# A change to a kernel

A Trainium2 kernel in Tile. Each change is traced through the code before it is run; then its result is given, and at the end why.

## The inputs

From the reference program:

~~~python
D_MODEL = 2048
BATCH = 1
SEQ = 256
DEPTH = 1
CHUNK = 64
PLE_DIM = 256
MIX_WIDTH = D_MODEL
SSM_WIDTH = MIX_WIDTH // 2
SSM_GROUP = 16
SSM_GROUPS = SSM_WIDTH // SSM_GROUP
SSM_STATE = 64
SB_WIDTH = MIX_WIDTH - SSM_WIDTH
SB_HEAD_DIM = 128
SB_HEADS = SB_WIDTH // SB_HEAD_DIM
Q_BLOCK = 128
D_FF = ((8 * D_MODEL // 3 + 255) // 256) * 256
EPS = 1e-6
DT_MIN = 1e-3
DT_MAX = 1e-1
LAMBDA_RE_MAX = -1e-4
kernel_name = "hybrid_s5_stickbreaking_macaron_layer"
_drawn_inputs = setup_inputs
def setup_inputs(seed: int = 0) -> dict:
    key = jax.random.key(seed)
    ks = iter(jax.random.split(key, 40))
    D, F = D_MODEL, D_FF
    G, H, P = SSM_GROUPS, SSM_GROUP, SSM_STATE
    def nrm(shape, scale):
        return scale * jax.random.normal(next(ks), shape, jnp.float32)
    def gain(n):
        return 1.0 + nrm((DEPTH, n), 0.02)
    n_idx = jnp.arange(P, dtype=jnp.float32)
    return {
        "x": nrm((BATCH, SEQ, D), 1.0),
        "p": nrm((DEPTH, BATCH, SEQ, PLE_DIM), 1.0),
        "ffn1_norm": gain(D),
        "ffn1_w_gate": nrm((DEPTH, D, F), D ** -0.5),
        "ffn1_w_up": nrm((DEPTH, D, F), D ** -0.5),
        "ffn1_w_down": nrm((DEPTH, F, D), F ** -0.5),
        "mix_norm": gain(D),
        "w_in": nrm((DEPTH, D, SSM_WIDTH + 3 * SB_WIDTH), D ** -0.5),
        "ssm_lambda_re": -0.5 + nrm((DEPTH, G, P), 0.01),
        "ssm_lambda_im": math.pi * jnp.broadcast_to(n_idx, (DEPTH, G, P)) + nrm((DEPTH, G, P), 0.01),
        "ssm_b_re": nrm((DEPTH, G, P, H), (2 * H) ** -0.5),
        "ssm_b_im": nrm((DEPTH, G, P, H), (2 * H) ** -0.5),
        "ssm_c_re": nrm((DEPTH, G, H, P), (2 * P) ** -0.5),
        "ssm_c_im": nrm((DEPTH, G, H, P), (2 * P) ** -0.5),
        "ssm_log_dt": jax.random.uniform(next(ks), (DEPTH, G), jnp.float32, math.log(DT_MIN), math.log(DT_MAX)),
        "ssm_d": nrm((DEPTH, SSM_WIDTH), 1.0),
        "ssm_w_glu": nrm((DEPTH, SSM_WIDTH, SSM_WIDTH), SSM_WIDTH ** -0.5),
        "ssm_b_glu": nrm((DEPTH, SSM_WIDTH), 0.01),
        "q_norm": gain(SB_HEAD_DIM),
        "k_norm": gain(SB_HEAD_DIM),
        "out_norm_ssm": gain(SSM_WIDTH),
        "out_norm_sb": gain(SB_WIDTH),
        "w_out": nrm((DEPTH, MIX_WIDTH, D), MIX_WIDTH ** -0.5),
        "ffn2_norm": gain(D),
        "ffn2_w_gate": nrm((DEPTH, D, F), D ** -0.5),
        "ffn2_w_up": nrm((DEPTH, D, F), D ** -0.5),
        "ffn2_w_down": nrm((DEPTH, F, D), F ** -0.5),
        "ple_norm": gain(D),
        "w_ple_gate": nrm((DEPTH, D, D), D ** -0.5),
        "w_ple_proj": nrm((DEPTH, PLE_DIM, D), PLE_DIM ** -0.5),
        "ple_post_norm": gain(D),
    }
def setup_inputs(seed=0):
    import zlib
    import numpy as np
    out = dict(_drawn_inputs(seed))
    spreads = {}
    factors = {'ffn1_norm': 7.188,
     'mix_norm': 4.053,
     'ssm_lambda_re': 200.0,
     'ssm_b_re': 3.282,
     'ssm_b_im': 3.354,
     'ssm_c_re': 3.289,
     'ssm_c_im': 3.296,
     'ssm_b_glu': 64.0,
     'q_norm': 8.0,
     'k_norm': 8.0,
     'out_norm_ssm': 58.72,
     'out_norm_sb': 51.536,
     'ffn2_norm': 24.95,
     'ple_norm': 64.0,
     'ple_post_norm': 200.0}
    for name, (base, spread) in spreads.items():
        noise = np.random.default_rng([zlib.crc32(name.encode()), seed]).standard_normal(out[name].shape)
        drawn = base * np.exp(spread * noise) if base else spread * noise
        out[name] = jnp.asarray(drawn.astype(out[name].dtype))
    for name, factor in factors.items():
        out[name] = (out[name] * factor).astype(out[name].dtype)
    return out
~~~

## The kernel

This version passes the check below. Parts that the changes do not touch are left out, as marked.

~~~python
import math
from contextlib import ExitStack, contextmanager
import concourse.bass as bass
import concourse.tile as tile
from concourse import mybir
from concourse._compat import with_exitstack
from concourse.masks import make_identity
F32 = mybir.dt.float32
F32R = mybir.dt.float32r
I32 = mybir.dt.int32
AF = mybir.ActivationFunctionType
ALU = mybir.AluOpType
AX = mybir.AxisListType
P = 128
# ... lines 15 to 23 left out
NB = 512
# ... lines 25 to 28 left out
def layer_kernel(ctx: ExitStack, tc: tile.TileContext, a: dict, shapes: dict, out: bass.AP):
    nc = tc.nc
    _, T, D = shapes["x"]
    F = shapes["ffn1_w_gate"][2]
    SW = shapes["ssm_d"][1]
# ... lines 34 to 38 left out
    TT = T // P
# ... lines 40 to 47 left out
    wp = ctx.enter_context(tc.tile_pool(name="wts", bufs=4))
    actp = ctx.enter_context(tc.tile_pool(name="act", bufs=1))
    comp = ctx.enter_context(tc.tile_pool(name="com", bufs=1))
    dramp = ctx.enter_context(tc.tile_pool(name="scratch", bufs=1, space=bass.MemoryType.DRAM))
    accp = ctx.enter_context(tc.tile_pool(name="acc", bufs=4, space=bass.MemoryType.PSUM))
    auxp = ctx.enter_context(tc.tile_pool(name="aux", bufs=2, space=bass.MemoryType.PSUM))
    count = [0]
    def uid(s):
        count[0] += 1
        return f"{s}_{count[0]}"
    def get(pool, tag, width=1024, bufs=1):
        return pool.tile([P, width], F32, tag=tag, name=uid(tag), bufs=bufs)
    def com(tag):
        return get(comp, tag, *{"sg": (1024, 1), "h": (1024, 2), "sq": (NB, 1), "mid": (2048, 1)}[tag])
    def phase(name):
        return tc.tile_pool(name=name, bufs=1, reuse_waits="tile")
    def aux(s="aux"):
        return auxp.tile([P, 1024], F32, tag="aux", name=uid(s))
    def acc(s="acc"):
        return accp.tile([P, NB], F32, tag="acc", name=uid(s))
    def small(n=8):
        return smp.tile([P, 8], F32, tag="sm", name=uid("sm"))[:, :n]
    def halves(kind):
        return [
            actp.tile([P, 4, T], F32R, tag=kind + s, name=uid(kind + s), bufs={"n": 4, "h": 2}[kind])
            for s in ("hi", "lo")
        ]
# ... lines 75 to 78 left out
    def step():
        for g in list(beside):
            if next(g, beside) is beside:
                beside.remove(g)
    def finish(g):
        for _ in g:
            pass
    def put_off(steps, fn, *args):
        def g():
            for _ in range(steps):
                yield
            fn(*args)
        return start(g())
# ... lines 92 to 101 left out
        nc.scalar.activation(tri_r, u, AF.Copy, scale=-1.0)
        nc.scalar.activation(late_r, u, AF.Copy, scale=-(2.0 ** 100))
        nc.scalar.copy(ident_r, ident)
        nc.scalar.activation(all_r, ones, AF.Copy, scale=-1.0)
    xt = [[], []]
    def place_x():
        for t in range(TT):
            x = wp.tile([P, ND, NB], F32, tag="raw", name=uid("x"), bufs=5)
            xt[t][:] = [x[:, n, :] for n in range(ND)]
    def fetch_x(rows):
        place_x()
        for n in range(ND):
            for t in range(TT):
                nc.gpsimd.dma_start(xt[t][n], rows[t * P : (t + 1) * P, n * NB : (n + 1) * NB])
# ... lines 116 to 120 left out
    def load_turned(n):
        turned = com("h" if n != 2 else "sg")
        (nc.scalar if n == 1 else nc.sync).dma_start(
            turned, a["turned"][:, NCOL + 4 * n * T : NCOL + (4 * n + 4) * T]
        )
        return turned
    widths = [KD] * 4 + [NH] * 4 + [1] * 2
    NCOL = sum(widths)
    gains = cpool.tile([P, NCOL + T], F32, name="gains")
    nc.scalar.dma_start(gains, a["turned"][:, : NCOL + T])
    def col(name, k, n=1):
        c0 = sum(widths[: COLUMNS.index(name)])
        return gains[:, c0 + k : c0 + k + n]
    def split(hi, lo, src, scale=None, pinned=False):
        if scale is None:
            copy = nc.scalar.copy(hi, src)
            if pinned:
                pin(copy)
            rest = nc.vector.tensor_tensor(out=lo, in0=src, in1=hi.bitcast(F32), op=ALU.subtract)
            return copy.ins, rest.ins
        else:
            split_each(hi.unsqueeze(1), lo.unsqueeze(1), src.unsqueeze(1), [scale])
    def split_each(hi, lo, src, scales):
        for j, scale in enumerate(scales):
            nc.scalar.activation(hi[:, j], src[:, j], AF.Copy, scale=scale)
        for j, scale in enumerate(scales):
            nc.vector.scalar_tensor_tensor(
                out=lo[:, j], in0=src[:, j], scalar=scale, in1=hi[:, j].bitcast(F32),
                op0=ALU.mult, op1=ALU.subtract,
# ... lines 150 to 162 left out
    def turn_blocks(mid, src, t, k0, nk):
        nc.vector.transpose(
            mid[:, :, t, k0 : k0 + nk, :].rearrange("p q f b -> p f q b"),
            src.rearrange("p (f q b) -> p f q b", f=nk, q=4),
        )
    def turn_quarters(out, mid, steps):
        def g():
            for _ in range(steps):
                yield
            for i in range(4):
                for q in range(4):
                    nc.sync.dma_start(
                        out[32 * q : 32 * q + 32].rearrange("p (t i w) -> p t i w", t=TT, i=4)[:, :, i],
                        mid[32 * i : 32 * i + 32, q].rearrange("p t f b -> p t (f b)"),
# ... lines 177 to 183 left out
    def warm_up(n):
        ps = aux()
        for _ in range(n):
            pin(nc.tensor.matmul(ps[:, :P], lhsT=ones, rhs=ones, start=True, stop=True))
    def quarter(w, kb, n0):
        return w[n0 // NB, kb].rearrange("p (j n) -> p j n", n=NB)
    def first_quarters(w, xn):
        rest = com("h")
        raws = [wp.tile([P, 4, NB], F32, tag="raw", name=uid("raw"), bufs=5) for _ in range(2)]
        src = [quarter(w, i, 0) for i in range(2)]
        for j in range(2):
            nc.sync.dma_start(raws[0][:, j, :], src[0][:, j, :])
        nc.scalar.dma_start(rest[:, : 3 * T], a["turned"][:, NCOL + T : NCOL + 4 * T])
        nc.sync.dma_start(raws[0][:, 2:, :], src[0][:, 2:, :])
        second = xn.laid(1)
        for j in range(0, 4, 2):
            nc.sync.dma_start(raws[1][:, j : j + 2, :], src[1][:, j : j + 2, :])
        part = halves("n")
        parts = [[wp.tile([P, 2, NB], F32R, tag=s, name=uid(s)) for s in ("whi", "wlo")] for _ in range(2)]
        for j in range(4):
            xj = rest[:, (j - 1) * T : j * T] if j else gains[:, NCOL:]
            xhi, xlo = (u[:, j, :] for u in part)
            whi, wlo = (u[:, j % 2, :] for u in parts[j // 2])
            gain = col(xn.gain, j)
            if j:
                pin(nc.scalar.activation(xhi, xj, AF.Copy, scale=gain))
            else:
                pin(nc.vector.tensor_scalar(xhi, xj, gain, None, op0=ALU.mult))
            pin(nc.scalar.copy(whi, raws[0][:, j, :]))
            pin(nc.vector.scalar_tensor_tensor(
                out=xlo, in0=xj, scalar=gain, in1=xhi.bitcast(F32), op0=ALU.mult, op1=ALU.subtract
            ))
            pin(nc.vector.tensor_tensor(out=wlo, in0=raws[0][:, j, :], in1=whi.bitcast(F32), op=ALU.subtract))
        xn.parts[0] = part
        xn.parted(1, second.rearrange("p (j s) -> p j s", j=4))
        return [(h, *parts[h]) for h in range(2)], weight_split(raws[1], 4)
    ring = [None, 0]
    def weight_pair():
        extra, i = ring
        ring[1] += 1
        pool, tags = (extra, ("shi", "slo")) if extra and i % 7 % 2 else (wp, ("whi", "wlo"))
        return [
            pool.tile([P, 2, NB], F32R, tag=s, name=uid(s), bufs=3 if pool is extra else None) for s in tags
        ]
    @contextmanager
    def sums_phase(name):
        with phase(name) as pool:
            yield pool
            ring[0] = None
    def weight_split(raw, nk, own=None):
        for h in range(nk // 2):
            if own:
                hi, lo = (own.tile([P, 2, NB], F32R, name=uid(s)) for s in ("whi", "wlo"))
            else:
                hi, lo = weight_pair()
            split(hi, lo, raw[:, 2 * h : 2 * h + 2, :])
            yield h, hi, lo
    def weight_halves(w, k0, nk, n0, own=None):
# ... lines 242 to 259 stand in the diff
            part = act(k0 // 4)
            quarter = first[k0 // 4] if k0 // 4 < len(first) else weight_halves(w, k0, min(4, nkt - k0), n0)
            for half in list(quarter):
                k = k0 + 2 * half[0]
                gemm_half(ps, (part, half), range(TT), k == 0, k + 2 == nkt)
                if first and half[0] == 0 and k0 + 4 < nkt:
                    act(k0 // 4 + 1)
                step()
        return ps
    def gemm_pair(act, ws, nkt):
        ps = [[acc(), acc()] for _ in ws]
        last = nkt // 4 - 1
        for ks in (range(last - 1), (last - 1,), (last,)):
            for (w, n0), banks in zip(ws, ps):
                for k in ks:
                    part = act(k)
                    for half in list(weight_halves(w, 4 * k, 4, n0)):
                        gemm_half(banks, (part, half), range(TT), k + half[0] == 0, k == last and half[0] == 1)
                        step()
                if last in ks:
                    yield banks
    def gemm_resident(act, w, n0, nkt, own, own_k, parts=1):
        halves = []
        for k0 in range(0, nkt, 4):
            part = act(k0 // 4)
            for half in weight_halves(w, k0, min(4, nkt - k0), n0, own=own if k0 < own_k else None):
                halves.append((part, half))
        for t in range(TT):
            n = parts if t == TT - 1 else 1
            for c in range(n):
                ps = acc()[:, : NB // n]
                for i, half in enumerate(halves):
                    gemm_half({t: ps}, half, (t,), i == 0, i == len(halves) - 1, slice(c * NB // n, (c + 1) * NB // n))
                yield ps
    class Normed:
        def __init__(self, gain, laid=None, kinds="nnnn", late=1):
            self.early = ND - late
            self.kinds = kinds
            self.gain = gain
            self.laid = laid
            self.parts = {}
            self.mid = None
            self.ss = [small(ND) for _ in range(TT)]
            self.r = None
        def block(self, n):
            if self.laid:
                ps = self.laid(n)
            elif n < self.early:
                if n % 2 == 0 or self.mid is None:
                    self.mid = com("mid")
                mid = self.mid[:, n % 2 * 1024 : n % 2 * 1024 + 1024].rearrange(
                    "p (q t f b) -> p q t f b", q=4, t=TT, b=32
                )
                out = com("h")
                for t in range(TT):
                    turn_blocks(mid, xt[t][n], t, 0, 4)
                soon = n >= ND - 2
                turn_quarters(out, mid, 4 if soon else 6)
                put_off(9 if soon else 11, self.parted, n, by_tile(out, 4))
                put_off(1, self.squares, n)
                return
            else:
                ps = aux()
                for t in range(TT):
                    for j in range(4):
                        pin(nc.tensor.transpose(
                            ps[:, j * T + t * P : j * T + (t + 1) * P], xt[t][n][:, j * P : (j + 1) * P], ident
                        ))
            self.parted(n, ps.rearrange("p (j s) -> p j s", j=4))
            if not self.laid:
                put_off(1, self.squares, n)
        def parted(self, n, turned):
            hi, lo = halves(self.kinds[n])
            views = (hi, lo) if len(turned.shape) == 3 else (in_32(u) for u in (hi, lo))
            split_each(*views, turned, [col(self.gain, 4 * n + j) for j in range(4)])
            self.parts[n] = (hi, lo)
        def squares(self, n):
            for t in range(TT):
                pin(nc.scalar.activation(com("sq"), xt[t][n], AF.Square, accum_out=self.ss[t][:, n : n + 1]))
            if n == ND - 1:
                s = small(TT)
                for t in range(TT):
                    nc.vector.tensor_reduce(out=s[:, t : t + 1], in_=self.ss[t], axis=AX.X, op=ALU.add)
                self.r = rsqrt_mean(s, D, TT)
        def __call__(self, k):
            if k not in self.parts:
                self.block(k)
# ... lines 347 to 355 stand in the diff
        )
        if pinned:
            pin(added)
        return u.rearrange("p j n -> p (j n)").rearrange("p (j x b) -> p j x b", j=4, b=32)
    def sum_forms(pool, u, kind="n"):
        sums = pool.tile([P, 2, NB], F32, tag="sum", name=uid("rows"), bufs=2)
        s = sums.rearrange("p j n -> p (j n)").rearrange("p (z j x b) -> p z j x b", z=4, j=2, b=32)
        (a11, a21), (a12, a22) = ([u[:, k : k + 2, 4 * t : 4 * t + 4] for t in range(TT)] for k in (0, 2))
        for z, (x, y, op) in enumerate((
            (a21, a22, ALU.subtract), (s[:, 0], a11, ALU.subtract),
            (a11, a21, ALU.subtract), (a12, s[:, 1], ALU.add),
        )):
            nc.vector.tensor_tensor(out=s[:, z], in0=x, in1=y, op=op)
        both = halves(kind)
        split(*both, sums.rearrange("p j n -> p (j n)").rearrange("p (z t) -> p z t", z=4))
        return both
    class Seven:
        def __init__(self, act, sums, ws, pool, turns):
            self.act, self.sums, self.ws, self.pool, self.turns = act, sums, ws, pool, turns
            self.banks = {}
            self.begun = set()
        def bank(self, z):
            if z not in self.banks:
                if z in (1, 2, 4, 5):
                    self.banks[z] = acc()
                else:
                    double = aux()
                    for i, zz in enumerate((6, 7) if z in (6, 7) else (3, 8)):
                        self.banks[zz] = double[:, i * NB : (i + 1) * NB]
                    self.banks[6.7 if z in (6, 7) else 3.8] = double
            return self.banks[z]
        def begin(self, z):
            fresh = z not in self.begun
            self.begun.add(z)
            return fresh
        def product(self, z, left, src, final):
            self.multiply(z, left, self.prepare(src), final)
        def prepare(self, src):
            hi, lo = weight_pair()
            self.last = split(hi, lo, src)
            return hi, lo
        def multiply(self, z, left, parts, final):
            hi, lo = parts
            ps = self.bank(z)
            begin = self.begin(z)
            lh, ll = left
            for j in range(2):
                nc.tensor.matmul(ps, lhsT=lh[j], rhs=hi[:, j], start=begin and j == 0, stop=False)
                nc.tensor.matmul(ps, lhsT=ll[j], rhs=hi[:, j], start=False, stop=False)
            for j in range(2):
                nc.tensor.matmul(ps, lhsT=lh[j], rhs=lo[:, j], start=False, stop=z in final and j == 1)
        def add(self, x, y):
            t = self.pool.tile([P, 2, NB], F32, tag="sum", name=uid("sum"), bufs=2)
            nc.vector.tensor_tensor(out=t, in0=x, in1=y, op=ALU.add)
            return t
        def load(self, kb):
            raws = []
            for w, n0 in self.ws:
                raw = wp.tile([P, 4, NB], F32, tag="raw", name=uid("raw"), bufs=5)
                nc.sync.dma_start(raw, quarter(w, kb, n0))
                raws.append(raw)
            return [raw[:, 2 * h : 2 * h + 2, :] for raw in raws for h in range(2)]
        def lefts(self, kb):
            parts, sums = self.act(kb), self.sums(kb)
            def whole(k, t):
                return [[u[:, 2 * k + j, t * P : (t + 1) * P] for j in range(2)] for u in parts]
            def summed(z):
                return [[u[:, z, j * P : (j + 1) * P] for j in range(2)] for u in sums]
            return whole, summed
        def single(self, kb, one, six, seven):
            b11, b21, b12, b22 = self.load(kb)
            whole, summed = self.lefts(kb)
            final = shared
            t1 = self.add(b11, b12)
            nc.gpsimd.dma_start(b12, b22, accum_op=ALU.add)
            self.product(1, whole(0, 0), b11, final)
            self.product(5, summed(0), t1, final)
            step()
            t2 = self.add(t1, b22)
            self.product(2, whole(1, 0), b21, final)
            parts = self.prepare(t2)
            nc.scalar.copy(one, self.bank(1))
            self.banks[6] = self.bank(1)
            self.multiply(6, summed(1), parts, final)
            step()
            t4 = self.add(t2, b21)
            self.product(4, whole(1, 1), t4, final)
            self.product(3, summed(3), b22, final)
            step()
            copied, rest = self.last
            with tc.issue_after(rest):
                added = nc.vector.tensor_tensor(out=six, in0=self.bank(6), in1=one, op=ALU.add)
            with tc.issue_after(copied), tc.issue_after(added.ins):
                parts = self.prepare(b12)
            self.banks[7] = self.bank(1)
            self.multiply(7, summed(2), parts, final)
            put_off(0, nc.vector.tensor_tensor, seven, self.bank(7), six, ALU.add)
            step()
        def chunk(self, kb, final=()):
            if ring[0] is None:
                ring[:] = [self.turns, 0]
            b11, b21, b12, b22 = self.load(kb)
            whole, summed = self.lefts(kb)
            t1 = self.add(b11, b12)
            nc.gpsimd.dma_start(b12, b22, accum_op=ALU.add)
            self.product(1, whole(0, 0), b11, final)
            self.product(5, summed(0), t1, final)
            step()
            t2 = self.add(t1, b22)
            self.product(6, summed(1), t2, final)
            t4 = self.add(t2, b21)
            self.product(4, whole(1, 1), t4, final)
            step()
            self.product(2, whole(1, 0), b21, final)
            self.product(3, summed(3), b22, final)
            copied, rest = self.last
            step()
            with tc.issue_after(copied), tc.issue_after(rest):
                self.product(7, summed(2), b12, final)
            step()
        def column(self, side, kbs, final=False):
            zs = ((2, 4), (3, 8))[side]
            w, n0 = self.ws[side]
            for kb in kbs:
                part = self.act(kb)
                for half in list(weight_halves(w, 4 * kb, 4, n0)):
                    end = final and kb == kbs[-1] and half[0] == 1
                    for t in range(TT):
                        ps = self.bank(zs[t])
# ... lines 485 to 490 stand in the diff
        pools = ExitStack()
        early = 6 if bg else 0
        alone = (3, 5) if bg else ()
        sevens = pools.enter_context(sums_phase(f"sums{i}"))
        hp = pools.enter_context(phase(f"h{i}"))
        side = ExitStack()
        prep = bg(side) if bg else None
        turns = sevens
        sums = []
        mids = {}
        def turned(hp, f, hh):
            pair, n_pair = f // 2, min(2, NF - f // 2 * 2) * 4
            if f % 2 == 0:
                mids[pair] = com("mid")[:, : 128 * TT * n_pair].rearrange(
                    "p (q t f b) -> p q t f b", q=4, t=TT, b=32
                )
            for t in range(TT):
                turn_blocks(mids[pair], hh[:, t * NB : (t + 1) * NB], t, f % 2 * 4, 4)
            if f % 2 or f == NF - 1:
                hf = get(hp, f"hT{pair}", T * n_pair)
                turn_quarters(hf, mids[pair], 8)
                hT.append(by_tile(hf, n_pair))
        for f in range(NF):
            for kb, (at, steps) in enumerate(((2, 8), (5, 11))):
                if bg and f == at:
                    put_off(steps, lambda kb: sums.append(sum_forms(sevens, whole_rows(sevens, xn(kb), pinned=True), "h")), kb)
            if prep and f == early:
                finish(prep)
                side.close()
# ... lines 520 to 525 stand in the diff
                def opened(s, g=gate_cols, u=up_cols):
                    nc.scalar.copy(g[0], s.bank(1))
                    nc.vector.tensor_tensor(out=u[0], in0=s.bank(6), in1=g[0], op=ALU.add)
                    nc.vector.tensor_tensor(out=u[1], in0=s.bank(7), in1=u[0], op=ALU.add)
                def gated(s, g=gate_cols, u=up_cols, hh=hh):
                    for z, (ps, other) in enumerate(((s.bank(2), g[0]), (s.bank(4), u[1]))):
                        nc.vector.tensor_tensor(out=g[z], in0=ps, in1=other, op=ALU.add)
                        nc.scalar.activation(g[z], g[z], AF.Silu, scale=xn.rs(z))
                    v = hh.rearrange("p (t n) -> p t n", t=TT)
                    nc.vector.tensor_tensor(
                        out=v, in0=s.bank(5).unsqueeze(1).to_broadcast([P, TT, NB]), in1=v, op=ALU.subtract
                    )
                s = Seven(xn, lambda kb: sums[kb], ((wg, f * NB), (wu, f * NB)), sevens, turns)
                if f == 0:
                    sums.append(sum_forms(sevens, whole_rows(sevens, xn(0))))
                    s.column(0, (1,))
                    s.column(1, (1,))
                    s.chunk(0, shared)
                    put_off(0, opened, s)
# ... lines 545 to 551 stand in the diff
                else:
                    s.chunk(0)
                    s.column(0, (2, 3))
                    s.chunk(1, (*shared, 2, 4))
                    put_off(0, opened, s)
                put_off(0, gated, s)
                def ended(s, g=gate_cols, u=up_cols, hh=hh, f=f, hp=hp):
                    nc.vector.tensor_tensor(out=hh, in0=s.banks[3.8], in1=hh, op=ALU.add)
                    for t in range(TT):
                        nc.vector.scalar_tensor_tensor(
                            out=u[t], in0=u[t], scalar=xn.rs(t), in1=g[t], op0=ALU.mult, op1=ALU.mult
                        )
                    put_off(2, turned, hp, f, hh)
                s.column(1, (1, 2, 3) if f in alone else (2, 3) if f else (3,), True)
                if f in alone:
                    put_off(0, ended, s)
                else:
                    ended(s)
                continue
            def gate():
                for t in range(TT):
                    nc.scalar.activation(sg[:, t * NB : (t + 1) * NB], pg[t], AF.Silu, scale=xn.rs(t))
            first = ()
            if f == 0:
                warm_up(10)
                first = first_quarters(wg, xn)
            pg = gemm_block(xn, wg, f * NB, KD, first)
            sg = com("sg")
            if f == 0:
                for n in range(ND):
                    put_off(n, load_x, n)
                    put_off(n + 2, xn.squares, n)
                put_off(6, gate)
            else:
                gate()
            pu = gemm_block(xn, wu, f * NB, KD)
            if prep and f == 0:
                start(prep)
            hh = com("h")
            for t in range(TT):
                nc.vector.scalar_tensor_tensor(
                    out=hh[:, t * NB : (t + 1) * NB], in0=pu[t], scalar=xn.rs(t),
                    in1=sg[:, t * NB : (t + 1) * NB], op0=ALU.mult, op1=ALU.mult,
                )
            put_off(2, turned, hp, f, hh)
        fetch_x(a["x"][0] if bg else scr_x)
        def rows(k):
            return hT[k // 2][:, k % 2 * 4 : k % 2 * 4 + 4]
        def act(k):
            hi, lo = halves("h")
            split(in_32(hi), in_32(lo), rows(k))
            return hi, lo
        def gather(x, ps, scale):
            nc.vector.scalar_tensor_tensor(out=x, in0=ps, scalar=scale, in1=x, op0=ALU.mult, op1=ALU.add)
        def opened(s, n):
            sg = com("sg")
            one, six = sg[:, :NB], sg[:, NB:]
            nc.scalar.copy(one, s.bank(1))
# ... lines 610 to 623 left out
        parts, forms = {}, {}
        def kept(kb):
            if kb not in parts:
                if len(parts) == 2:
                    del parts[next(iter(parts))]
                parts[kb] = act(kb)
            return parts[kb]
        def summed(kb):
            if kb not in forms:
                forms[kb] = sum_forms(sevens, rows(kb))
            return forms.pop(kb) if kb == 0 or n else forms[kb]
        for n in range(0, ND, 2):
            def end(side):
                m = n + side
                for t, z in enumerate(((2, 4), (3, 8))[side]):
                    gather(xt[t][m], s.bank(z), 0.5)
                put_off(0 if m == ND - 2 or m == ND - 1 and m < nxt.early else 2, nxt.block, m)
            s = Seven(kept, summed, ((wd, n * NB), (wd, (n + 1) * NB)), sevens, turns)
            plan = plans[n // 2]
            left = sum(kind == "s" for kind, _ in plan)
            for kind, kb in plan:
                final = (kind, kb) == plan[-1]
                if kind == "f":
                    forms[kb] = sum_forms(sevens, rows(kb))
                    continue
                if kind == "s":
                    left -= 1
                    s.chunk(kb, () if left else shared)
                    if not left:
                        put_off(0, opened, s, n)
                    continue
                for side in range(2):
                    s.column(side, (kb,) if kind == "c" else kb[:: 1 - 2 * side], final)
                    if final:
                        end(side)
        pools.close()
    NQ = NR // 8
    scr = {
        name: [dramp.tile([P, 1024], F32, name=f"scr_{name}_{q}") for q in range(NQ)] for name in ("m1", "cp", "rot")
# ... lines 663 to 666 left out
    def s5_prep(pools):
# ... lines 668 to 670 left out
        V, tt, ts, stt = nc.vector, nc.vector.tensor_tensor, nc.vector.tensor_scalar, nc.vector.scalar_tensor_tensor
# ... lines 672 to 699 left out
        ts(lr, lr, LAMBDA_RE_MAX, None, op0=ALU.min)
# ... lines 701 to 706 left out
        ts(t0, t0, MAGIC, None, op0=ALU.subtract)
# ... lines 708 to 712 left out
        nc.scalar.activation(t1, th, AF.Sin, scale=0.5)
# ... lines 714 to 765 left out
        ps = aux()
# ... lines 767 to 805 left out
        for _ in range(2):
# ... lines 807 to 821 left out
        def load(q):
            bc, bt, coef = get(sub, "bc", 512, 2), get(sub, "bt"), get(sub, "coef")
            nc.sync.dma_start(bc, a["ssm_bc"][:, q * 512 : (q + 1) * 512])
            nc.sync.dma_start(bt, a["ssm_b_turned"][:, q * 1024 : (q + 1) * 1024])
            for g in range(2):
                for z in range(SL):
                    p0 = 64 * g + HC * z
                    nc.gpsimd.dma_start(coef[p0 : p0 + HC, :], cfs[g, z, q].partition_broadcast(HC))
            return bc, bt, coef
# ... lines 831 to 833 left out
        for _ in range(2):
            yield
        for q in range(NQ):
# ... lines 837 to 874 left out
            both = [u.rearrange("p (i c) -> p i c", i=2) for u in temps(1024)]
# ... lines 876 to 902 left out
        for _ in range(3):
# ... lines 904 to 930 left out
    def s5_main(pool, zpool):
# ... lines 932 to 935 left out
        def load(q, names):
            for n in names:
                ld[q][n] = get(pool, n, 1024, 2 if n == "rot" else 1)
                nc.sync.dma_start(ld[q][n], scr[n][q])
# ... lines 940 to 945 left out
        def quarter(w, e, i):
            return w[:, e * 512 + i * 256 : e * 512 + (i + 1) * 256]
# ... lines 948 to 970 left out
        def both(w):
            return w.rearrange("p (e i c) -> p e i c", e=2, i=2)
        def turns(q, i):
# ... lines 974 to 1064 left out
    HB = NB // DH
    def qk_block(pool, dst, n, ps, xn, scale):
        qs, sq = com("sg"), com("h")
# ... lines 1068 to 1086 left out
    def qk_scale(pool, dst, n, pt, scale):
        dst[n] = get(pool, f"{'q' if dst is qT else 'k'}{n}")
        copy = nc.scalar.activation(dst[n], pt, AF.Copy, scale=scale)
        if dst is kT and n == 1:
            pin(copy)
    def attn_scores(pool, begins):
        W = NB + 2 * P
# ... lines 1094 to 1099 left out
        def scores(hp):
            n, h0 = hp // 2, (hp % 2) * 2
            ps = aux()
            for d in diag(ps):
                pin(nc.tensor.matmul(
                    d, lhsT=ident_r, rhs=late_r.unsqueeze(1).to_broadcast([P, 2, P]), start=True, stop=False,
                    skip_group_check=True,
# ... lines 1107 to 1127 left out
        def parts(hp):
            ps, sp = st[hp]
            hi = pool.tile([P, W], F32R, tag="sph", name=uid("sph"), bufs=2)
            lo = pool.tile([P, W], F32R, tag="spl", name=uid("spl"), bufs=2)
            split(hi, lo, sp)
            st[hp] = ps, (hi, lo)
        def passes(hp):
            ps, both = st[hp]
# ... lines 1136 to 1149 left out
        for hp, b in enumerate(begins):
            for steps, stage in ((0, scores), (2, exps), (4, logs), (5, parts), (7, passes), (9, weights)):
                put_off(b + steps, stage, hp)
    def rms(steps, sq_acc, n):
        res = []
        def sums():
# ... lines 1156 to 1165 left out
    def add_square(pool, total, src, first):
        if first:
            nc.scalar.activation(total, src, AF.Square)
        else:
            sq = get(pool, "sqp", T, 6)
            nc.scalar.activation(sq, src, AF.Square)
            nc.gpsimd.tensor_tensor(out=total, in0=total, in1=sq, op=ALU.add)
    def attn_out(pool, n, parts, sq_acc):
        ps = aux()
        for h in range(HB):
            hh = n * HB + h
# ... lines 1177 to 1186 left out
        def evacuate():
            hi, lo = halves("n")
# ... lines 1189 to 1195 left out
    def glu_in(zs, k):
        both = halves("h")
# ... lines 1198 to 1202 left out
    def glu(pool, zs):
        w = a["ssm_w_glu"]
        sq_acc = get(pool, "sqg", T)
        parts = []
        for n in range(SW // NB):
            ps = [acc(), acc()]
            for k0 in range(0, SW // P, 4):
                zhi, zlo = zs[k0 // 4]
                for h, hi, lo in weight_halves(w, k0, 4, n * NB):
                    for part in range(2):
                        for j in range(2):
                            kt = k0 + 2 * h + j
                            for c in range(4):
# ... lines 1216 to 1218 left out
                                if part == 0:
# ... lines 1220 to 1223 left out
                                    nc.tensor.matmul(
                                        o, lhsT=hi[:, j, cs], rhs=zlo[:, zj, :], start=False, stop=False,
                                        skip_group_check=True,
# ... lines 1227 to 1233 left out
            sg, y = com("sg"), com("h")
            hi, lo = halves("n")
# ... lines 1236 to 1286 left out
    both = gemm_pair(lambda k: yss[k], [(sides[0], n * NB) for n in range(2)], SW // P)
    for n, side in ((0, 0), (1, 0), (0, 1), (1, 1), (2, 0), (2, 1), (3, 0), (3, 1)):
        y, r = ((yss, rss), (ysb, rsb))[side]
        ps = next(both) if n < 2 and not side else gemm_block(lambda k: y[k], sides[side], n * NB, SW // P)
# ... lines 1291 to 1304 left out
    def fetch_p():
        rows = com("sq")
# ... lines 1307 to 1324 left out
    def gate_block(ps):
        gate = com("h")
# ... lines 1327 to 1330 left out
        ps = gemm_block(lambda k: pT, a["w_ple_proj"], n * NB, PD // P)
        for t in range(TT):
            ple(n, t, gate, ps[t])
    wg = a["w_ple_gate"]
# ... lines 1335 to 1346 left out
        for t, (ps, other) in enumerate(((s.bank(2), h0[0]), (s.bank(4), h1[1]))):
# ... lines 1348 to 1350 left out
    with sums_phase("sums3") as sevens:
        forms = {1: sum_forms(sevens, whole_rows(sevens, npl(1)), "h")}
# ... lines 1353 to 1370 left out
    gate = com("h")
    gates = gemm_resident(npl, a["w_ple_gate"], n * NB, KD, own, KD - 8)
    projs = gemm_resident(lambda k: pT, a["w_ple_proj"], n * NB, PD // P, own, PD // P, 2)
    def add(t, n_, r):
        x, g = xt[t][n_], es[n_][:, t * NB : (t + 1) * NB]
        nc.vector.scalar_tensor_tensor(out=x, in0=g, scalar=r, in1=x, op0=ALU.mult, op1=ALU.add)
        nc.sync.dma_start(out[0, t * P : (t + 1) * P, n_ * NB : (n_ + 1) * NB], x)
# ... lines 1378 to 1389 left out
    W = NB // 2
    early, part, ms, root, r, tmp = (small(1) for _ in range(6))
    nc.vector.tensor_reduce(out=early, in_=ss[t][:, : ND - 1], axis=AX.X, op=ALU.add)
    nc.vector.tensor_scalar(early, early, 1.0 / D, EPS, op0=ALU.mult, op1=ALU.add)
    cols = [slice(t * NB + c * W, t * NB + (c + 1) * W) for c in range(2)]
# ... lines 1395 to 1411 left out
    both = aux()
    pin(nc.tensor.matmul(both[:, :NB], lhsT=ident, rhs=xt[t][by_pe], start=True, stop=False, skip_group_check=True))
    for _ in range(10):
        pin(nc.tensor.matmul(
            both[:, NB:], lhsT=ident_r, rhs=pT[0].rearrange("p j t -> p (j t)"), start=True, stop=True,
            skip_group_check=True,
        ))
    both = both[:, :NB]
# ... lines 1420 to 1424 left out
    nc.scalar.activation(diag, ident, AF.Copy, scale=r)
    nc.tensor.matmul(
        both, lhsT=diag, rhs=es[by_pe][:, t * NB : (t + 1) * NB], start=False, stop=True, skip_group_check=True
# ... lines 1428 to 1442 left out
def laid_out(inputs):
    import numpy as np
    a = {n: np.asarray(v) for n, v in inputs.items()}
    def turned(v):
        return v.T.reshape(-1, P, v.shape[0]).transpose(1, 0, 2).reshape(P, -1)
    def halves(v):
        v = v.reshape(-1, 2, *v.shape[1:]).copy()
        v[1::2] = v[1::2, ::-1].copy()
        v = v.reshape(-1, 4, 2, *v.shape[1:]).swapaxes(1, 2).reshape(v.shape)
        return np.moveaxis(v, 0, 2).reshape(P, v.shape[0], *v.shape[3:])
# ... lines 1453 to 1464 left out
    def by_quarters(w):
        k, n = w.shape
        rows = min(4 * P, k)
# ... lines 1468 to 1471 left out
    step = order[:P]
# ... lines 1473 to 1504 left out
~~~

## The check

Each version is built for the chip and then run in the instruction-level simulator with its race detector on. The run must end, and the outputs must be finite and agree with the reference within bounds. A version can fail by a data race, a semaphore race, a deadlock, NaN or inf, wrong values, a read of memory that it has not written, or a refusal by the build. The simulator fills memory that was never written with NaN and refuses most reads of bytes that still belong to an earlier tile. Tile gives a tile its slot at its first write; tiles of one tag take their slots in the order in which the code first writes them, while other ready work may be reordered; a deadlock over slots is found when the kernel is built. The race detector takes semaphore waits and drains, with what follows from them, as order. Queue order serves between TensorE's matmuls and transposes, except in the row-tile case below; on another engine it does not order a compute instruction's write after an earlier compute instruction's read, whatever the distance. It also counts as data races, when nothing orders them, two engines on one PSUM bank and 32-partition quadrant, reads included; two matmuls from different row tiles of one tiling mode into one bank and quadrant; and two Pool instructions in which different Q7 cores both read or both write the same 16 partitions, the cores being counted from each operand's start partition. A wait on an engine's compute instruction covers its earlier compute instructions. Most reads of SBUF or PSUM bytes last written under another tensor's name are refused, padding included.

## Change 1, to the kernel above

~~~diff
--- before.py
+++ after.py
@@ -242,18 +242,24 @@
         raw = wp.tile([P, 4, NB], F32, tag="raw", name=uid("raw"), bufs=5)
         nc.sync.dma_start(raw[:, :nk, :], quarter(w, k0 // 4, n0))
         return weight_split(raw, nk, own)
-    def gemm_half(ps, half, ts, start, stop, cols=slice(0, NB)):
+    def gemm_half(ps, half, ts, start, stop, cols=slice(0, NB), any_group=False):
         (ahi, alo), (h, hi, lo) = half
         for j in range(2):
             for t in ts:
                 lh = ahi[:, 2 * h + j, t * P : (t + 1) * P]
                 ll = alo[:, 2 * h + j, t * P : (t + 1) * P]
-                nc.tensor.matmul(ps[t], lhsT=lh, rhs=hi[:, j, cols], start=start and j == 0, stop=False)
-                nc.tensor.matmul(ps[t], lhsT=ll, rhs=hi[:, j, cols], start=False, stop=False)
+                nc.tensor.matmul(
+                    ps[t], lhsT=lh, rhs=hi[:, j, cols], start=start and j == 0, stop=False, skip_group_check=any_group
+                )
+                nc.tensor.matmul(
+                    ps[t], lhsT=ll, rhs=hi[:, j, cols], start=False, stop=False, skip_group_check=any_group
+                )
         for j in range(2):
             for t in ts:
                 lh = ahi[:, 2 * h + j, t * P : (t + 1) * P]
-                nc.tensor.matmul(ps[t], lhsT=lh, rhs=lo[:, j, cols], start=False, stop=stop and j == 1)
+                nc.tensor.matmul(
+                    ps[t], lhsT=lh, rhs=lo[:, j, cols], start=False, stop=stop and j == 1, skip_group_check=any_group
+                )
     def gemm_block(act, w, n0, nkt, first=()):
         ps = [acc(), acc()]
         for k0 in range(0, nkt, 4):
@@ -347,9 +353,9 @@
             return self.parts[k]
         def rs(self, t):
             return self.r[:, t : t + 1]
-    def whole_rows(pool, parts, pinned=False):
+    def whole_rows(pool, parts, pinned=False, into=None):
         hi, lo = parts
-        u = pool.tile([P, 2, NB], F32, tag="sum", name=uid("whole"), bufs=2)
+        u = pool.tile([P, 2, NB], F32, tag="sum", name=uid("whole"), bufs=2) if into is None else into
         added = nc.vector.tensor_tensor(
             out=u.rearrange("p j n -> p (j n)"), in0=hi.bitcast(F32).rearrange("p j t -> p (j t)"),
             in1=lo.bitcast(F32).rearrange("p j t -> p (j t)"), op=ALU.add,
@@ -485,6 +491,107 @@
                         gemm_half({t: ps}, (part, half), (t,), self.begin(zs[t]), end)
                     step()
     shared = (1, 5, 6, 7)
+    def wide_forms(pool, wholes, kind="n"):
+        (a11, a21), (a12, a22) = ([u[:, :, 4 * t : 4 * t + 4] for t in range(TT)] for u in wholes)
+        pairs, first = [], None
+        for z in (0, 2):
+            sums = pool.tile([P, 2, NB], F32, tag="sum", name=uid("rows"), bufs=2)
+            s = sums.rearrange("p j n -> p (j n)").rearrange("p (z j x b) -> p z j x b", z=2, j=4, b=32)
+            if z == 0:
+                first = s
+            for i, (x, y) in enumerate(((a21, a22), (a11, s[:, 0])) if z == 0 else ((a11, a21), (a12, first[:, 1]))):
+                nc.vector.tensor_tensor(out=s[:, i], in0=x, in1=y, op=ALU.subtract)
+            pairs.append(sums)
+        forms = []
+        for sums in pairs:
+            both = halves(kind)
+            split(*both, sums.rearrange("p j n -> p (j n)").rearrange("p (z t) -> p z t", z=4))
+            forms.append([u.rearrange("p j t -> p (j t)").rearrange("p (z j t) -> p z j t", z=2, t=P) for u in both])
+        return forms
+    class Wide:
+        def __init__(self, act, forms, ws, pool, turns):
+            self.act, self.forms, self.ws, self.pool, self.turns = act, forms, ws, pool, turns
+            self.last = None
+        def load(self, side, kb):
+            w, n0 = self.ws[side]
+            raw = wp.tile([P, 4, NB], F32, tag="raw", name=uid("raw"), bufs=5)
+            nc.sync.dma_start(raw, quarter(w, kb, n0))
+            return [raw[:, 2 * h : 2 * h + 2, :] for h in range(2)]
+        def prepare(self, src):
+            parts = []
+            for u in src:
+                hi, lo = weight_pair()
+                self.last = split(hi, lo, u)
+                parts.append((hi, lo))
+            return parts
+        def whole(self, kb, t):
+            return [[u[:, j, t * P : (t + 1) * P] for j in range(4)] for u in self.act(kb)]
+        def summed(self, z):
+            return [[u[:, z % 2, j] for j in range(4)] for u in self.forms[z // 2]]
+        def multiply(self, ps, left, parts, start):
+            lh, ll = left
+            for h, (hi, lo) in enumerate(parts):
+                for j in range(2):
+                    k = 2 * h + j
+                    nc.tensor.matmul(
+                        ps, lhsT=lh[k], rhs=hi[:, j], start=start and k == 0, stop=False, skip_group_check=True
+                    )
+                    nc.tensor.matmul(ps, lhsT=ll[k], rhs=hi[:, j], start=False, stop=False, skip_group_check=True)
+                for j in range(2):
+                    nc.tensor.matmul(
+                        ps, lhsT=lh[2 * h + j], rhs=lo[:, j], start=False, stop=h == 1 and j == 1,
+                        skip_group_check=True,
+                    )
+            step()
+        def handed(self, out, ps):
+            nc.scalar.activation(out, ps, AF.Copy, scale=-1.0)
+        def seven(self):
+            if ring[0] is None:
+                ring[:] = [self.turns, 0]
+            b11, b12 = self.load(0, 0), self.load(1, 0)
+            b22, b21 = self.load(1, 1), self.load(0, 1)
+            b2, b5 = acc(), acc()
+            p = self.prepare(b11)
+            self.multiply(b2, self.whole(0, 0), p, True)
+            t = [self.pool.tile([P, 2, NB], F32, tag="sum", name=uid("sum"), bufs=2) for _ in range(2)]
+            def add(x, y):
+                for h in range(2):
+                    nc.vector.tensor_tensor(out=t[h], in0=x[h], in1=y[h], op=ALU.add)
+            add(b11, b12)
+            for h in range(2):
+                nc.gpsimd.dma_start(b12[h], b22[h], accum_op=ALU.add)
+            p = self.prepare(t)
+            self.multiply(b5, self.summed(0), p, True)
+            double = aux()
+            b3, b8 = double[:, :NB], double[:, NB:]
+            add(t, b22)
+            p = self.prepare(t)
+            self.handed(b3, b2)
+            self.multiply(b3, self.summed(1), p, False)
+            p = self.prepare(b21)
+            self.multiply(b2, self.whole(1, 0), p, False)
+            b4 = acc()
+            p = self.prepare(b12)
+            self.handed(b4, b3)
+            self.multiply(b4, self.summed(2), p, False)
+            add(t, b21)
+            p = self.prepare(b22)
+            self.multiply(b3, self.summed(3), p, False)
+            p = self.prepare(t)
+            self.handed(b8, b4)
+            self.multiply(b4, self.whole(1, 1), p, False)
+            self.banks = ((b2, b4), (b3, b8))
+            self.double, self.five = double, b5
+        def column(self, side, kbs):
+            w, n0 = self.ws[side]
+            for kb in kbs:
+                part = self.act(kb)
+                for half in list(weight_halves(w, 4 * kb, 4, n0)):
+                    for t in range(TT):
+                        gemm_half(
+                            {t: self.banks[side][t]}, (part, half), (t,), False, kb == kbs[-1] and half[0] == 1, any_group=True
+                        )
+                    step()
     def ffn(i, xn, nxt, bg=None):
         wg, wu, wd = (a[f"ffn{i}_w_{s}"] for s in ("gate", "up", "down"))
         hT = []
@@ -520,6 +627,30 @@
                 prep = None
                 turns = pools.enter_context(phase(f"turns{i}"))
                 hp = pools.enter_context(phase(f"h{i}b"))
+            if not bg and f:
+                s = Wide(xn, sums, ((wg, f * NB), (wu, f * NB)), sevens, turns)
+                s.seven()
+                sg, hh, five = com("sg"), com("h"), com("sq")
+                def fifth(s=s, five=five):
+                    nc.scalar.copy(five, s.five)
+                def gate(s=s, sg=sg):
+                    for t in range(TT):
+                        nc.scalar.activation(sg[:, t * NB : (t + 1) * NB], s.banks[0][t], AF.Silu, scale=xn.rs(t))
+                put_off(0, fifth)
+                s.column(0, (2, 3))
+                put_off(1, gate)
+                s.column(1, (2, 3))
+                nc.vector.tensor_tensor(
+                    out=hh.rearrange("p (t n) -> p t n", t=TT), in0=s.double.rearrange("p (t n) -> p t n", t=TT),
+                    in1=five.unsqueeze(1).to_broadcast([P, TT, NB]), op=ALU.add,
+                )
+                for t in range(TT):
+                    cols = slice(t * NB, (t + 1) * NB)
+                    nc.vector.scalar_tensor_tensor(
+                        out=hh[:, cols], in0=hh[:, cols], scalar=xn.rs(t), in1=sg[:, cols], op0=ALU.mult, op1=ALU.mult
+                    )
+                put_off(2, turned, hp, f, hh)
+                continue
             if f >= early or f in alone:
                 sg, hh = com("sg"), com("h")
                 gate_cols, up_cols = ([u[:, t * NB : (t + 1) * NB] for t in range(TT)] for u in (sg, hh))
@@ -545,7 +676,8 @@
                     s.column(0, (2,))
                     s.column(1, (2,))
                     s.column(0, (3,), True)
-                    sums.append(sum_forms(sevens, whole_rows(sevens, xn(1))))
+                    both = com("mid").rearrange("p (k j n) -> p k j n", k=2, j=2)
+                    sums = wide_forms(sevens, [whole_rows(sevens, xn(kb), into=both[:, kb]) for kb in range(2)])
                 elif f in alone:
                     s.single(0, gate_cols[0], *up_cols)
                     s.column(0, (1, 2, 3), True)
~~~

### Trace

1. The hunks in order.
- `gemm_half` gains `any_group`, passed as `skip_group_check` to its three matmuls. The default is False.
- `whole_rows` gains `into`, which replaces the "sum" tile as the output.
- `wide_forms` and `Wide` are new. They use tags "sum" (2 slots), "nhi"/"nlo" (4), "raw" (5), the weight ring, three `acc` banks (of 4) and one `aux` tile (of 2).
- The `not bg and f` branch runs `Wide` for f = 1..10 in the second ffn. It uses "sg", "h" and "sq".
- In the f == 0 path, `sums` is rebound to two wide forms, with the whole rows held in a "mid" tile.

2. `gemm_half`: does the default alter other callers? False is the checked mode, and flags and operands are otherwise the same. Closed.

3. Shapes in `wide_forms`. `both = com("mid").rearrange("p (k j n) -> p k j n", k=2, j=2)` turns 2048 into 2·2·512, so `both[:, kb]` is [P,2,512], the shape that `whole_rows` flattens. Its result is [P,4,8,32]. `u[:, :, 4 * t : 4 * t + 4]` is [P,4,4,32], and `s[:, i]` has z=2, j=4, x=4, b=32, the same shape. The split copies flat 1024 into [P,4,256], and the last rearrange reads it as (z 2)(j 4)(t 128). `summed(z)` picks `u[:, z % 2, j]`, which is [P,128]. Layouts agree.

4. Values of the forms: s0 = a21−a22, s1 = a11−s0, s2 = a11−a21, s3 = a12−s1. Here a11 and a21 come from kb 0, a12 and a22 from kb 1. `first[:, 1]` is s1, written in the first trip. Weights: b11 = gate kb 0, b12 = up kb 0, b21 = gate kb 1, b22 = up kb 1.

5. The algebra of `seven`. b2 = a11·b11 and b5 = s0·(b11+b12). b3 is seeded with −b2 and gains s1·(b11+b12+b22); call this −U.
- b2 gains a12·b21, which gives gate t0.
- b4 = U + s2·(b12+b22).
- b3 = −U + s3·b22. Expanding, −U + b5 = a11(b12+b22) − a21·b22 + a22·b22. With s3·b22 the total is a11·b12 + a12·b22, which is up t0.
- b8 = −b4 taken before its last product, and b8 + b5 = a21·b12 + a22·b22, which is up t1.
- b4 then gains a22·(b11+b12+b22+b21), giving a21·b11 + a22·b21, which is gate t1.
The add `in0=s.double ... in1=five` gives b5 to both halves. `column` adds kb 2 and 3 to all four banks, so all 16 k-tiles are covered. Signs close.

6. The seeds. `handed` writes b3, b4 and b8 from ScalarE, and later matmuls have `start=False`. The Trainium skill (PSUM) says that engine writes neither set nor clear the written bits, and a matmul without the first flag overwrites where the bit is clear. Do the slots have every bit set? Acc slots: f = 0 uses banks 1, 2, 4 and 5 as four live acc tiles, all four slots, each written over 512 columns and 128 partitions. Within `Wide`, `start=True` on b2 and b5 clears and then resets whole banks. A later b4 in any of these slots finds all bits set.

7. Aux slots. At f = 0, `column(1, (1,))` takes the 3/8 tile, live until `ended`. `chunk(0, shared)` takes the 6/7 tile while the first is live. These are both slots, and all four banks are written over 512 columns. What could clear bits afterwards? With the default `late=1`, `Normed.block(3)` transposes into `aux()` in 128-column pieces, which would leave only the last piece's bits set if each piece clears the bank. It would matter only if issued after the 6/7 tile of f = 0.

8. When that block is issued. The call site for the second norm lies in omitted lines (1291 to 1304). The ffn's own `end` defers its last late block by 2 steps. A like delay falls in the first columns of f = 0, and `column(0, (1,))` plus `column(1, (1,))` already give four steps before `chunk`. In either place before `chunk`, the 6/7 tile must take or follow any transposed slot while 3/8 holds the other. No later aux tile before `Wide` is printed in this branch, and for f ≥ 1 only `double` is allocated. Closed as far as the printed lines reach.

9. Ordering and bank conflicts. `self.handed(b3, b2)` reads b2 after its product; `multiply(b2, whole(1, 0))` comes later in program order, so Tile puts a wait on it. b3 and b8 are separate banks of one tile. `handed` touches two banks on ScalarE; TensorE on either waits through the tracker. ScalarE writes fp32 into PSUM, which is legal.

10. The accumulating DMA: `nc.gpsimd.dma_start(b12[h], b22[h], accum_op=ALU.add)` for h = 0, 1. `add(b11, b12)` reads b12 earlier, and `prepare(b12)` reads it later. The two halves are disjoint bytes, so no two accumulates meet. It is issued from Pool, as the skill's DMA page requires. `b22` is only read. Closed.

11. The in-place sums: `add(t, b22)` writes `t[h]` after `prepare(t)` read it on ScalarE and VectorE; Tile tracks both. The two `t` tiles fill the two "sum" slots. The two sums tiles in `wide_forms` are first written before them and released by their splits. No cycle.

12. Pools. "raw": four live loads of five slots; b11 is freed after its product and sum, so `column` can proceed. Ring pairs: two per `prepare`, used at once, against 4 and 3 slots. Acc: b2, b5 and b4 against four. The next trip's b5 needs a release; `fifth` is emitted within `column(0)` and `gate` within `column(1)`, both before the next trip. Aux: one per trip of two.

13. "n" slots: if the earlier two forms and the four norm parts fitted six split tiles, the new count while f ≥ 1 is the same. The old `sums[0]` is last read in `chunk(0)` of f = 0, before `wide_forms` writes. The norm's `kinds` argument is in omitted lines, but the live count does not grow.

14. "mid": the whole rows are read only by the form subtractions. The next "mid" writer is `turned` for f = 0, deferred two steps after `ended`, hence later. "sq" is written by `fifth` and read by the add at the end of the same trip; squares of this norm precede.

15. Late closures: `put_off(1, gate)` is followed by four steps of `column(1)`, so "sg" is written before the product with `sg[:, cols]`. `fifth` has the four steps of `column(0)`. The default arguments bind this trip's `s`, and `s.banks` exists after `seven`. The lambda `sums[kb]` of f = 0 is called only in `chunk(0)`, before the rebinding.

16. The final VectorE add has one PSUM input and one SBUF broadcast, which is legal. The scalar products compute (up·r)·silu(gate·r), as the plain path does.

17. Weighing: the riskiest access is accumulation onto ScalarE seeds. It is held by f = 0 having written all 512 columns of all eight banks with matmuls, and by no printed 128-column writer following before the last `Wide`. The omitted timing of the last norm block is the remaining doubt, which would show as wrong values. The forecast is a pass.

Verdict before the run: it passes the check (chance of passing: 80 in 100).

### Result

The version passed the check.

## Why change 1 passed

A near version deadlocked:

~~~text
DeadlockException: Deadlock detected!
Tile rows_1665_9396 (needed by I-9397, InstTensorTensor from kernel.py::503) is waiting for a slot of tag 'sum' of pool 'sums2' (bufs=2); all of that tag's slots are held by whole_1663_9392, whole_1664_9394.
Tile raw_1723_9658 (needed by I-9659, InstDMACopy from kernel.py::243) is waiting for a slot of tag 'raw' of pool 'wts' (bufs=5); all of that tag's slots are held by raw_1676_9452, raw_1677_9454, raw_1678_9456, raw_1679_9458, raw_1718_9623.
If the tiles on a line above must be live at the same time, raise bufs= for their tag or give some of them another tag.
  line 1630, in kernel: with tile.TileContext(nc) as tc:
~~~

From that version to this one:

~~~diff
--- before.py
+++ after.py
@@ -354,7 +354,7 @@
         def rs(self, t):
             return self.r[:, t : t + 1]
-    def whole_rows(pool, parts, pinned=False):
+    def whole_rows(pool, parts, pinned=False, into=None):
         hi, lo = parts
-        u = pool.tile([P, 2, NB], F32, tag="sum", name=uid("whole"), bufs=2)
+        u = pool.tile([P, 2, NB], F32, tag="sum", name=uid("whole"), bufs=2) if into is None else into
         added = nc.vector.tensor_tensor(
             out=u.rearrange("p j n -> p (j n)"), in0=hi.bitcast(F32).rearrange("p j t -> p (j t)"),
@@ -677,5 +677,6 @@
                     s.column(1, (2,))
                     s.column(0, (3,), True)
-                    sums = wide_forms(sevens, [whole_rows(sevens, xn(kb)) for kb in range(2)])
+                    both = com("mid").rearrange("p (k j n) -> p k j n", k=2, j=2)
+                    sums = wide_forms(sevens, [whole_rows(sevens, xn(kb), into=both[:, kb]) for kb in range(2)])
                 elif f in alone:
                     s.single(0, gate_cols[0], *up_cols)
~~~

The easiest place to break is the "sum" tag of pool `sums2`, which has `bufs=2`. `wide_forms` first writes two rows tiles under that tag, and both stay live until their splits. The whole rows must stay live while both are written: the second trip of `wide_forms` still reads `(a11, a21), (a12, first[:, 1])`, from both whole tiles.

In the near version `whole_rows` also took "sum" tiles, so four were needed over two slots. The message names this: `rows_1665_9396` waits while `whole_1663_9392` and `whole_1664_9394` hold every slot. Neither can be released, because its last reader comes after the waiting write. The "raw" line is likely a consequence, with five loads waiting for work behind the forms.

`both = com("mid").rearrange(...)` and `into=both[:, kb]` move the whole rows into one "mid" tile of 2048 columns, two times 1024. The two "sum" slots then suit exactly the two rows tiles, and the `t` tiles of `seven` take them after the splits. The next printed "mid" writer, `turned` for f = 0, is put off until after `ended`. The rule, that a tile waits for a slot while live tiles hold all of them, comes from the message and the stated slot rule.

The trace in hindsight. The forecast was right. Steps 11 and 14 decided it: "The two `t` tiles fill the two "sum" slots", with the two rows tiles before them, and whole rows in "mid" until `turned`. The trace ranked the ScalarE seeds above the slots and did not say why the whole rows had to leave "sum". Steps 7 and 8 rested on left-out lines for when the last norm block is issued, and step 13 on an unprinted `kinds`. The pass settles those doubts for the simulator: the slots suffice and the values agree. On a chip the seeds are not run.

To carry over. When a change builds several forms from tiles of the same tag, count the sources still to be read together with the outputs against that tag's `bufs`, up to each source's last reader.
